# A change to a kernel

A Trainium2 kernel in Tile. Each change is traced through the code before it is run; then its result is given, and at the end why.

## The inputs

From the reference program:

~~~python
D_MODEL = 1024
BATCH = 1
SEQ = 256
DEPTH = 1
N_MIXERS = 2
EPS = 1e-6
ATT_Q_HEADS = 16
ATT_KV_HEADS = 4
ATT_GROUP = ATT_Q_HEADS // ATT_KV_HEADS
ATT_HEAD_DIM = 64
WINDOW = 128
ATT_BLOCK = 128
REL_BUCKETS = 32
REL_MAX_DIST = 128
RET_HEADS = 4
RET_QK_DIM = D_MODEL // RET_HEADS
RET_V_DIM = 2 * RET_QK_DIM
RET_CHUNK = 128
ROPE_BASE = 10000.0
FFN_HIDDEN = -(-8 * D_MODEL // (3 * 256)) * 256
DEPTH_2 = 2
GRID_W = 64
CTX_LEN = 256
LN_EPS = 1e-5
HEAD_DIM = 64
N_HEADS_A = D_MODEL // (2 * HEAD_DIM)
V_DIM = 2 * HEAD_DIM
QK_W = N_HEADS_A * 2 * HEAD_DIM
V_W = N_HEADS_A * V_DIM
ATTN_OUT = V_W
ATTN_SCALE = HEAD_DIM ** -0.5
Q_BLOCK = 128
ROPE_AXIS_PAIRS = HEAD_DIM // 4
CHUNK = 128
SGU_GROUPS = 4
SGU_W = D_MODEL // 2
SGU_GC = SGU_W // SGU_GROUPS
AB_IN = 2 * QK_W + V_W + 2 * SGU_W
AB_OUT = ATTN_OUT + SGU_W
AB_SPLITS = [QK_W, 2 * QK_W, 2 * QK_W + V_W, 2 * QK_W + V_W + SGU_W]
POOL_WINDOWS = (2, 4, 8, 16)
N_POOL_GROUPS = len(POOL_WINDOWS)
P_HEADS = 8
def setup_inputs(seed=0):
    out = dict(first_inputs(seed))
    for name, value in second_inputs(seed + 1).items():
        if name != "x":
            out[name + "_2"] = value
    return out
def setup_inputs(seed=0):
    import zlib
    import numpy as np
    out = dict(_drawn_inputs(seed))
    spreads = {}
    factors = {'att_sink': 64.0,
     'mix_norm_pre': 3.535,
     'mix_norm_post': 2.702,
     'ffn_norm_post': 3.246,
     'ada_b_2': 2.995,
     'diff_lam_2': 5.476,
     'diff_norm_g_2': 23.652,
     'sgu_ln_g_2': 22.225,
     'sgu_ln_b_2': 45.488,
     'sgu_b_2': 7.431,
     'pool_scale_2': 4.878}
    for name, (base, spread) in spreads.items():
        noise = np.random.default_rng([zlib.crc32(name.encode()), seed]).standard_normal(out[name].shape)
        drawn = base * np.exp(spread * noise) if base else spread * noise
        out[name] = __import__('jax').numpy.asarray(drawn.astype(out[name].dtype))
    for name, factor in factors.items():
        out[name] = (out[name] * factor).astype(out[name].dtype)
    return out
~~~

## The kernel

This version passes the check below. Parts that the changes do not touch are left out, as marked.

~~~python
import math
from contextlib import ExitStack
import numpy as np
import concourse.bass as bass
import concourse.tile as tile
from concourse import mybir
from concourse._compat import with_exitstack
F32 = mybir.dt.float32
F32R = mybir.dt.float32r
F16 = mybir.dt.float16
I32 = mybir.dt.int32
U32 = mybir.dt.uint32
AF = mybir.ActivationFunctionType
OP = mybir.AluOpType
AX = mybir.AxisListType.X
P = 128
D = 1024
KD = 8
NTOK = 256
FFT = 22
EPS = 1e-6
LN_EPS = 1e-5
ALPHA = 4.0 ** 0.25
LAM_INIT = 0.8 - 0.6 * math.exp(-0.3 * 0)
NEG = -3.0e38
GSC = 16384.0
PAIRS = [(a, 16 // (a + 1)) for a in range(16)]
NCAND = sum(n for _, n in PAIRS)
C_MPRE, C_MPOST, C_FPRE, C_FPOST = 0, 8, 16, 24
C_AB1, C_AB2 = 32, 80
C_LNG, C_LNB = 176, 208
C_DNG, C_SGUB, C_PSC = 240, 241, 245
NCOLS = 253
K_ID, K_REV, K_COS, K_SIN, K_CAND = 0, 128, 256, 384, 512
NK = 512 + 64
LOOK = 2
class _Weights:
    def __init__(self, plan, load, split):
        self.plan, self.load, self.split = plan, load, split
        self.raw, self.parts = {}, {}
        self.loaded = self.done = self.used = 0
    def load_to(self, n):
        while self.loaded < min(n, len(self.plan)):
            self.raw[self.loaded] = self.load(self.plan[self.loaded][1])
            self.loaded += 1
    def split_to(self, n):
        while self.done < min(n, len(self.plan)):
            self.load_to(self.done + 1)
            r = self.raw.pop(self.done)
            self.parts[self.done] = (r, None) if self.plan[self.done][2] == "raw" else self.split(
                r, self.plan[self.done][2])
            self.done += 1
            self.load_to(self.done + LOOK)
    def ahead(self, n):
        self.split_to(self.used + n)
    def use(self, key, look=LOOK):
        assert self.plan[self.used][0] == key, (self.plan[self.used][0], key)
        self.split_to(self.used + 1 + look)
        w = self.parts.pop(self.used)
        self.used += 1
        return w
def _plan(t):
# ... lines 63 to 66 left out
    p += [(("fo", k), t["ffn_out"][k], None) for k in range(FFT)]
    for g in AB_ORDER:
        p += [(("ab", g, k), t["ab_in"][g, k], None) for k in range(4)]
    p += [(("abo", k), t["ab_out"][k], None) for k in AB_OUT_ORDER]
# ... lines 71 to 76 left out
        def u(a, b):
            return [(("u", li, e), t["u"][li, e], None) for e in range(a, b)]
        def v(a, b, raw=()):
            return [(("v", li, e), t["v"][li, e], "raw" if e in raw else None) for e in range(a, b)]
        p += u(0, 112) + v(0, 16) + u(112, 128) + v(16, 64, V_RAW) + v(64, 128)
    return p
AB_ORDER = (2, 0, 6, 7, 3, 4, 1, 5)
AB_OUT_ORDER = (8, 9, 10, 11, 0, 1, 2, 3, 4, 5, 6, 7)
V_RAW = tuple(range(18, 60, 4))
@with_exitstack
def tile_two_blocks(ctx: ExitStack, tc: tile.TileContext, t: dict, taps=None):
# ... lines 88 to 90 left out
    const = ctx.enter_context(tc.tile_pool(name="const", bufs=1))
    p_t4 = ctx.enter_context(tc.tile_pool(name="t4", bufs=4))
    p_raw = ctx.enter_context(tc.tile_pool(name="raw", bufs=5))
    p_hi = ctx.enter_context(tc.tile_pool(name="hi", bufs=3))
    p_lo = ctx.enter_context(tc.tile_pool(name="lo", bufs=3))
    p_h = ctx.enter_context(tc.tile_pool(name="hT", bufs=1))
    p_big = ctx.enter_context(tc.tile_pool(name="big", bufs=7))
    p_s1 = ctx.enter_context(tc.tile_pool(name="s1", bufs=5))
    p_sm = ctx.enter_context(tc.tile_pool(name="sm", bufs=16))
    p_c8 = ctx.enter_context(tc.tile_pool(name="c8", bufs=6))
    p_pk = ctx.enter_context(tc.tile_pool(name="pk", bufs=1))
    ps_mm = ctx.enter_context(tc.tile_pool(name="mm", bufs=8, space=bass.MemoryType.PSUM))
    p_dr = ctx.enter_context(tc.tile_pool(name="dr", bufs=1, space=bass.MemoryType.DRAM))
    ctx.enter_context(tc.manual_schedule())
    adma = nc.scalar.dma_start
    vec, act, pool, pe, dma = nc.vector, nc.scalar, nc.gpsimd, nc.tensor, nc.sync.dma_start
    def tap(name, src, view=None):
        if name in taps:
            dma(out=taps[name] if view is None else view(taps[name]), in_=src)
    def tap_acc(name, acc):
        if name in taps:
            for i in range(4):
                y = s1(512)
                vec.tensor_copy(out=y, in_=acc[i])
                tap(name, y, lambda a, i=i: a[i // 2 * P:i // 2 * P + P, i % 2 * 512:i % 2 * 512 + 512])
    def mm(shape):
        n = int(np.prod(shape[1:]))
        v = ps_mm.tile([P, 512], F32, tag="mm", name="mm")[:, 0:n]
        return v.rearrange("p (a b) -> p a b", b=shape[2]) if len(shape) == 3 else v
    def t4(n=1024, dt=F32):
        b = p_t4.tile([P, 1024], F32, tag="t4", name="t4")
        return (b if dt == F32 else b.bitcast(dt))[:, 0:n]
    def s1(n=256, dt=F32):
        return p_s1.tile([P, 512], dt, tag="s1", name="s1")[:, 0:n]
    def sm(n):
        return p_sm.tile([P, 16], F32, tag="sm", name="sm")[:, 0:n]
    def c8():
        return p_c8.tile([P, 8], F32, tag="c8", name="c8")
    def big(dt=F32):
        return p_big.tile([P, 4096], dt, tag="big", name="big")
    def big_T(dt, n=16):
        b = big(dt).rearrange("p (k n) -> p k n", n=NTOK)
        return [b[:, i * n:(i + 1) * n, :] for i in range(16 // n)]
    def hT_tiles():
        return (p_h.tile([P, KD, NTOK], F32R, tag="hTh", name="hTh"),
                p_h.tile([P, KD, NTOK], F32R, tag="hTl", name="hTl"))
    def chunks_of(x):
        return [x[:, i // 2, (i % 2) * 512:(i % 2) * 512 + 512] for i in range(4)]
    def load(src):
        r = p_raw.tile([P, 1024], F32, tag="raw", name="raw")
        dma(out=r, in_=src)
        return r
    def hilo(src, hi, lo, eng=None):
        act.activation(out=hi, in_=src, func=AF.Copy)
        (eng or vec).tensor_tensor(out=lo, in0=src, in1=hi.bitcast(F32), op=OP.subtract)
    def split(r, eng):
        hi = p_hi.tile([P, 1024], F32R, tag="hi", name="hi")
        lo = p_lo.tile([P, 1024], F32R, tag="lo", name="lo")
        hilo(r, hi, lo, pool if eng == "pool" else vec)
        return hi, lo
    W = _Weights(_plan(t), load, split)
    def mm3(out, parts):
        n = len(parts)
        for i, (sh, sl, mh, ml) in enumerate(parts):
            pe.matmul(out, lhsT=sh, rhs=mh, start=(i == 0), stop=False)
            pe.matmul(out, lhsT=sh, rhs=ml, start=False, stop=False)
            pe.matmul(out, lhsT=sl, rhs=mh, start=False, stop=(i == n - 1))
    def gemm_t(out, w, hT):
        wh, wl = [x.rearrange("p (k c) -> p k c", c=P) for x in w]
        mm3(out, [(wh[:, k, :], wl[:, k, :], hT[0][:, k, :], hT[1][:, k, :]) for k in range(KD)])
# ... lines 161 to 163 left out
        for hf in halves:
# ... lines 165 to 174 left out
    TAIL = 2
    def gemm_rows(acc, sTs, keys, first=True, pumps=0):
        n = len(sTs)
        for k in range(n - TAIL):
            gemm_n(acc, sTs[k], W.use(keys[k]), first and k == 0, False)
            pump(pumps)
        return [(sTs[k], W.use(keys[k], n - k)) for k in range(n - TAIL, n)]
    def gemm_tail(acc, tail, hf):
        for i, (sT, w) in enumerate(tail):
            gemm_n(acc, sT, w, False, i == len(tail) - 1, (hf,))
    fill_q = []
    credit = [0.0]
    def fill(budget):
        credit[0] = min(credit[0] + budget, 3.0) if fill_q else 0.0
        while fill_q and credit[0] > 0:
            c, f = fill_q.pop(0)
            f()
            credit[0] -= c
    def fill_all():
        while fill_q:
            fill_q.pop(0)[1]()
    pending = []
    def pump(n):
        while n > 0 and pending:
            try:
                next(pending[0])
                n -= 1
            except StopIteration:
                pending.pop(0)
    def drain():
        pump(10 ** 6)
    mods = [const.tile([P, 48], F32, name=f"mod{i}") for i in range(4)]
    def ada(w, row, mod, bcol, chunks, group=8, loaded=None):
        chunks = list(chunks)
        nxt = None if loaded else load(w[chunks[0]])
        for i, j in enumerate(chunks):
            if loaded:
                r = loaded[i]
            else:
                r = nxt
                if i + 1 < len(chunks):
                    nxt = load(w[chunks[i + 1]])
            vec.scalar_tensor_tensor(out=r, in0=r, scalar=1.0, in1=row, op0=OP.mult, op1=OP.mult,
                                     accum_out=mod[:, j:j + 1])
            if j % group == group - 1:
                s = slice(j - group + 1, j + 1)
                vec.tensor_tensor(out=mod[:, s], in0=mod[:, s], in1=cols[:, bcol + s.start:bcol + s.stop], op=OP.add)
            yield
    def silu_row(row):
        act.activation(out=row, in_=row, func=AF.Silu)
        return row
    def row_of(col8):
        out = t4()
        for q in range(2):
            b = mm([P, 4, P])
            for i in range(4):
                pe.matmul(b[:, i, :], lhsT=col8[:, q * 4 + i:q * 4 + i + 1].to_broadcast([P, P]), rhs=ident,
                          start=True, stop=True)
            act.activation(out=out[:, q * 512:q * 512 + 512], in_=b.rearrange("p a b -> p (a b)"), func=AF.Copy)
        return out
    def row_dma(src):
        r = t4()
        dma(out=r, in_=src.partition_broadcast(P))
        return r
    def cmul(a, b):
        o = c8()
        vec.tensor_tensor(out=o, in0=a, in1=b, op=OP.mult)
        return o
    def fold(sc, sh, g=None, b=None):
        s = c8()
        if g is None:
            vec.tensor_scalar(out=s, in0=sc, scalar1=1.0, scalar2=None, op0=OP.add)
            return s, sh
        vec.scalar_tensor_tensor(out=s, in0=sc, scalar=1.0, in1=g, op0=OP.add, op1=OP.mult)
        if b is None:
            return s, sh
        o = c8()
        vec.scalar_tensor_tensor(out=o, in0=sc, scalar=1.0, in1=b, op0=OP.add, op1=OP.mult)
        vec.tensor_tensor(out=o, in0=o, in1=sh, op=OP.add)
        return s, o
    def T_banks(qs=range(4)):
        return {q: mm([P, 2, NTOK]) for q in qs}
    def T_half(bs, src, hf):
        for q, b in bs.items():
            for i in range(2):
                dc = q * 2 + i
                pe.transpose(b[:, i, hf * P:hf * P + P], src[:, hf, dc * P:dc * P + P], ident)
    def T_out(bs, sc, sh, dst, tapname=None, on_vec=(1, 3)):
        for q, b in bs.items():
            f = s1(512).rearrange("p (a b) -> p a b", b=NTOK)
            for i in range(2):
                dc = q * 2 + i
                a, o = sc[:, dc:dc + 1], sh[:, dc:dc + 1]
                if q in on_vec:
                    vec.tensor_scalar(out=f[:, i, :], in0=b[:, i, :], scalar1=a, scalar2=o, op0=OP.mult, op1=OP.add)
                else:
                    act.activation(out=f[:, i, :], in_=b[:, i, :], func=AF.Identity, scale=a, bias=o)
            if tapname:
                tap(tapname, f, lambda a, q=q: a[:, q * 2:q * 2 + 2, :])
            hilo(f, dst[0][:, q * 2:q * 2 + 2, :], dst[1][:, q * 2:q * 2 + 2, :])
    def rsqrt(out, var, eps, mul=1.0):
        n = out.shape[-1]
        v = sm(n)
        vec.tensor_scalar(out=v, in0=var, scalar1=mul, scalar2=eps, op0=OP.mult, op1=OP.add)
        pool.tensor_tensor(out=out, in0=v, in1=mhalf[:, 0:n], op=OP.pow)
    def rms_scale(chunks):
        ss = sm(2)
        for i in range(2):
            act.activation(out=s1(512), in_=chunks[i], func=AF.Square, scale=D ** -0.5, accum_out=ss[:, i:i + 1])
        v = sm(1)
        vec.scalar_tensor_tensor(out=v, in0=ss[:, 0:1], scalar=EPS, in1=ss[:, 1:2], op0=OP.add, op1=OP.add)
        r = sm(1)
        pool.tensor_tensor(out=r, in0=v, in1=mhalf[:, 0:1], op=OP.pow)
        return r
    def rms_mul(src, dst, hf, r):
        c, d = [chunks_of(z)[hf * 2:hf * 2 + 2] for z in (src, dst)]
        act.activation(out=d[0], in_=c[0], func=AF.Copy, scale=r)
        vec.tensor_scalar(out=d[1], in0=c[1], scalar1=r, scalar2=None, op0=OP.mult)
    def rms_half(src, dst, hf):
        rms_mul(src, dst, hf, rms_scale(chunks_of(src)[hf * 2:hf * 2 + 2]))
    def rms_rows(acc, row, hf):
        r = rms_scale(acc[hf * 2:hf * 2 + 2])
        y = [s1(512) for _ in range(2)]
        for i in range(2):
            vec.tensor_tensor(out=y[i], in0=acc[hf * 2 + i], in1=row[:, i * 512:i * 512 + 512], op=OP.mult)
        return y, r
    def rms_residual(yr, X, hf):
        y, r = yr
        for i, x in enumerate(chunks_of(X)[hf * 2:hf * 2 + 2]):
            vec.scalar_tensor_tensor(out=x, in0=y[i], scalar=r, in1=x, op0=OP.mult, op1=OP.add)
    def ln_stats(src):
        n = src.shape[-1]
        k = n // 512
        st_ = p_c8.tile([P, 2, 6], F32, tag="st", name="st")
        for i in range(k):
            vec.bn_stats(out=st_[:, i, :], in_=src[:, i * 512:i * 512 + 512])
        mv = sm(2)
        vec.bn_aggr(out=mv, in_=st_[:, 0:k, :])
        r = sm(1)
        rsqrt(r, mv[:, 1:2], LN_EPS)
        return mv[:, 0:1], r
    def ln_residual(acc, grow, X, n_out, hf):
        xc, nn = chunks_of(X), chunks_of(n_out)
        i = hf * 2
        for c in range(2):
            tmp = s1(512)
            vec.tensor_tensor(out=tmp, in0=acc[i + c], in1=grow[:, c * 512:c * 512 + 512], op=OP.mult)
            vec.scalar_tensor_tensor(out=xc[i + c], in0=xc[i + c], scalar=ALPHA, in1=tmp, op0=OP.mult, op1=OP.add)
        mu, r = ln_stats(X[:, hf, :])
        nb = sm(1)
        vec.scalar_tensor_tensor(out=nb, in0=mu, scalar=-1.0, in1=r, op0=OP.mult, op1=OP.mult)
        act.activation(out=nn[i + 1], in_=xc[i + 1], func=AF.Identity, scale=r, bias=nb)
        vec.tensor_scalar(out=nn[i], in0=xc[i], scalar1=r, scalar2=nb, op0=OP.mult, op1=OP.add)
    def affine(X, n, lgrow, lbrow, engines):
        for i, (xc, nn) in enumerate(zip(chunks_of(X), chunks_of(n))):
            s = slice((i % 2) * 512, (i % 2) * 512 + 512)
            e = engines[i]
            e.tensor_tensor(out=xc, in0=nn, in1=lgrow[:, s], op=OP.mult)
            e.tensor_tensor(out=xc, in0=xc, in1=lbrow[:, s], op=OP.add)
    cols = const.tile([P, NCOLS], F32, name="cols")
    kst = const.tile([P, NK], F32, name="kst")
    xn = big().rearrange("p (z s d) -> p z s d", z=2, s=2)
    X, N = xn[:, 0], xn[:, 1]
    xspill = p_dr.tile([NTOK, D], F32, name="xspill")
    crow = t4()
    dma(out=crow, in_=t["c"].partition_broadcast(P))
    mhalf = const.tile([P, 2], F32, name="mhalf")
# ... lines 342 to 349 left out
    def kv_load(k):
        dma(out=kvw[:, k * 1024:k * 1024 + 1024], in_=t["att_kv"][k])
# ... lines 352 to 360 left out
    first = ada(t["ada1"], crow, mod1, C_AB1, order, 2, early)
    next(first)
    ident = kst[:, K_ID:K_ID + P]
    rev = kst[:, K_REV:K_REV + P]
# ... lines 365 to 367 left out
    rb = const.tile([32, 16], F32, name="rb")
    sink = const.tile([P, 16], F32, name="sink")
    oh = t4(512)
    msk = t4(512)
    btab = p_dr.tile([16, 512], F32, name="btab")
# ... lines 373 to 375 left out
    adma(out=sink, in_=t["sink"].partition_broadcast(P))
    next(first)
    b = mm([P, 512])
    pe.matmul(b[0:16, :], lhsT=rb, rhs=oh[0:32, :], start=True, stop=True)
    bs = T_banks()
    for hf in range(2):
        rms_half(X, N, hf)
        T_half(bs, N, hf)
        next(first)
    vec.tensor_tensor(out=msk[0:16, :], in0=b[0:16, :], in1=msk[0:16, :], op=OP.add)
    dma(out=btab, in_=msk[0:16, :])
    hT = hT_tiles()
# ... lines 388 to 393 left out
    s1c = const.tile([P, 8], F32, name="s1c")
    for k2 in range(4):
        j = k2 * 2
        for _ in range(4):
            next(first, None)
        vec.scalar_tensor_tensor(out=s1c[:, j:j + 2], in0=mod1[:, 8 + j:10 + j], scalar=1.0,
                                 in1=cols[:, C_MPRE + j:C_MPRE + j + 2], op0=OP.add, op1=OP.mult)
        T_out({k2: bs[k2]}, s1c, mod1[:, 0:8], hT, "h1", ())
        wh, wl = split(kvw[:, k2 * 1024:k2 * 1024 + 1024], None)
        for kk in range(2):
            k = j + kk
# ... lines 405 to 418 left out
    def q_tile(j):
        b = mm([P, NTOK])
        gemm_t(b, W.use(("q", j), 1), hT)
        act.activation(out=qT[:, j, :], in_=b, func=AF.Copy, scale=0.125)
    for hf in range(2):
# ... lines 424 to 427 left out
        for hf in range(2):
# ... lines 429 to 431 left out
    for hf in range(2):
        pe.matmul(b[:, 1 - hf, :], lhsT=rev, rhs=kv[:, hf, 256:512], start=True, stop=True)
    act.activation(out=vR, in_=b, func=AF.Copy)
    pending.append(ada(t["ada1"], crow, mod1, C_AB1, range(16, 40)))
    oTh, oTl = big_T(F32R, 8)
    pT_all = big()
    pT_buf = [pT_all[:, 512 * i:512 * i + 512].rearrange("p (s q) -> p s q", q=NTOK) for i in range(8)]
    st = {}
    def a_scores(u):
# ... lines 441 to 446 left out
        for hf in range(2):
            pe.matmul(b[:, hf, :], lhsT=qT[pr, j, hf * P:hf * P + P], rhs=kT[pr, kt, :], start=True, stop=True)
        lg = s1(512).rearrange("p (s q) -> p s q", q=NTOK)
        for hf in range(2):
            vec.tensor_tensor(out=lg[:, hf, :], in0=b[:, hf, :],
                              in1=biases[head // 8][:, head % 8, P * hf:P * hf + NTOK], op=OP.add)
        m = sm(2)
        vec.tensor_reduce(out=m, in_=lg, axis=AX, op=OP.max)
        nm = sm(2)
        vec.tensor_scalar(out=nm, in0=m, scalar1=sk, scalar2=-1.0, op0=OP.max, op1=OP.mult)
        st["l", u] = lg, nm, sk
    def a_exp(u):
        lg, nm, sk = st.pop(("l", u))
        dn = sm(4)
        for hf in range(2):
            act.activation(out=lg[:, hf, :], in_=lg[:, hf, :], func=AF.Exp, bias=nm[:, hf:hf + 1],
                           accum_out=dn[:, hf:hf + 1])
        act.activation(out=dn[:, 2:4], in_=nm, func=AF.Exp, bias=sk)
        st["e", u] = lg, dn
    def a_norm(u):
        lg, dn = st.pop(("e", u))
        rc = sm(2)
        vec.tensor_tensor(out=rc, in0=dn[:, 0:2], in1=dn[:, 2:4], op=OP.add)
        vec.reciprocal(out=rc, in_=rc)
        vec.tensor_scalar(out=lg[:, 0, :], in0=lg[:, 0, :], scalar1=rc[:, 0:1], scalar2=None, op0=OP.mult)
        act.activation(out=lg[:, 1, :], in_=lg[:, 1, :], func=AF.Copy, scale=rc[:, 1:2])
        st["p", u] = lg
    def a_transpose(u):
        lg = st.pop(("p", u))
        b = mm([P, 2, NTOK])
        for s in range(2):
            for hf in range(2):
                pe.transpose(b[:, s, hf * P:hf * P + P], lg[:, hf, s * P:s * P + P], ident)
        pT = pT_buf[u % 8]
        act.activation(out=pT, in_=b, func=AF.Copy)
        st["t", u] = pT
    def a_values(u):
        j, par = divmod(u, 2)
        pT = st.pop(("t", u))
        if par == 0:
            st["o", j] = mm([P, NTOK])
        o = st["o", j]
        kvh = 2 * (j // 4) + par
        for s in range(2):
            pe.matmul(o[64 * par:64 * par + 64, :], lhsT=vR[:, s, kvh * 64:kvh * 64 + 64], rhs=pT[:, s, :],
                      start=(s == 0), stop=(s == 1))
    def a_out(j):
        hilo(st.pop(("o", j)), oTh[:, j, :], oTl[:, j, :])
    acc_o = []
    def o_tile(k):
        if k == 0:
            acc_o.extend(mm([P, 512]) for _ in range(4))
        gemm_n(acc_o, (oTh[:, k, :], oTl[:, k, :]), W.use(("o", k)), k == 0, False)
    for u in range(16 + 5):
        if u == 12:
            prow_c = cmul(mod1[:, 16:24], cols[:, C_MPOST:C_MPOST + 8])
        if 0 <= u - 1 < 16:
            a_norm(u - 1)
        if u < 16:
            a_scores(u)
        if u >= 5 and u % 2 == 1 and (u - 5) // 2 < 8:
            a_out((u - 5) // 2)
        if u % 2:
            W.ahead(2)
        if 0 <= u - 2 < 16:
            a_transpose(u - 2)
        if 0 <= u - 3 < 16:
            a_values(u - 3)
        if u < 16:
            a_exp(u)
        if u % 2 == 0 and u // 2 + 1 < 8:
            q_tile(u // 2 + 1)
        if u >= 16:
            o_tile(u - 16)
        pump(2 if u in (13, 17, 20) else 1)
    acc = acc_o
    prow = row_of(prow_c)
    tail = gemm_rows(acc, [(oTh[:, k, :], oTl[:, k, :]) for k in range(5, 8)], [("o", k) for k in range(5, 8)], False)
    bs = T_banks()
    gemm_tail(acc, tail, 0)
    gemm_tail(acc, tail, 1)
    yr = [rms_rows(acc, prow, 0)]
    rms_residual(yr[0], X, 0)
    drain()
    s2c, b2c = fold(mod1[:, 32:40], mod1[:, 24:32], cols[:, C_FPRE:C_FPRE + 8])
    yr.append(rms_rows(acc, prow, 1))
    r0 = rms_scale(chunks_of(X)[0:2])
    rms_residual(yr[1], X, 1)
    rms_mul(X, N, 0, r0)
    T_half(bs, N, 0)
    r1 = rms_scale(chunks_of(X)[2:4])
    W.ahead(1)
    rms_mul(X, N, 1, r1)
    T_half(bs, N, 1)
    W.ahead(2)
    tap("x1a", X, lambda a: a.rearrange("(s p) d -> p s d", p=P))
    hT = hT_tiles()
    T_out(bs, s2c, b2c, hT)
    cT = big_T(F32R, 8)
    CB = big()
    rp = [CB[:, 512 * i:512 + 512 * i] for i in range(4)]
    crow2 = CB[:, 2048:3072]
    ccrow = CB[:, 3072:4096]
    dma(out=ccrow, in_=t["c_ctx"].partition_broadcast(P))
    dma(out=crow2, in_=t["c_2"].partition_broadcast(P))
    for hf in range(2):
        dma(out=N[:, hf, :], in_=t["ctx"][hf * P:hf * P + P, :])
    mod2, mod3, modc = mods[1], mods[2], mods[3]
    pending.append(ada(t["ada2"][0], ccrow, modc, C_AB2, range(0, 16)))
    pending.append(ada(t["ada1"], crow, mod1, C_AB1, range(40, 48)))
    pending.append(ada(t["ada2"][0], crow2, mod2, C_AB2, range(0, 48)))
    uh, ul = big_T(F32R)[0], big_T(F32R)[0]
    uh2, ul2 = big_T(F32R, 8)
    uT = [(uh[:, j, :], ul[:, j, :]) if j < 16 else (uh2[:, j - 16, :], ul2[:, j - 16, :]) for j in range(FFT)]
    def ff_post(j, b):
        a = s1()
        act.activation(out=a, in_=b[:, 0, :], func=AF.Silu)
        u = s1()
        vec.tensor_tensor(out=u, in0=a, in1=b[:, 1, :], op=OP.mult)
        hilo(u, uT[j][0], uT[j][1])
    prev = None
    for j in range(FFT):
        b = mm([P, 2, NTOK])
        gemm_t(b[:, 0, :], W.use(("fi", j, 0)), hT)
        if j == 0:
            silu_row(ccrow)
            silu_row(crow2)
        if prev is not None:
            ff_post(*prev)
        pump(2 if j % 4 == 3 else 1)
        gemm_t(b[:, 1, :], W.use(("fi", j, 1)), hT)
        prev = (j, b)
        if j == 16:
            sc, sh = fold(modc[:, 8:16], modc[:, 0:8])
        if j >= 18:
            bs = T_banks([j - 18])
            for hf in range(2):
                T_half(bs, N, hf)
            T_out(bs, sc, sh, cT)
    ff_post(*prev)
    acc = [mm([P, 512]) for _ in range(4)]
    for k in range(FFT - 4):
        gemm_n(acc, uT[k], W.use(("fo", k)), k == 0, False)
        pump(1 if k % 4 else 0)
    prow = row_of(cmul(mod1[:, 40:48], cols[:, C_FPOST:C_FPOST + 8]))
    tail = gemm_rows(acc, uT[-4:], [("fo", k) for k in range(FFT - 4, FFT)], False, 1)
    sc, sh = fold(mod2[:, 8:16], mod2[:, 0:8])
    gemm_tail(acc, tail, 0)
    gemm_tail(acc, tail, 1)
    bs = T_banks()
    yr = rms_rows(acc, prow, 0)
    rms_residual(yr, X, 0)
    T_half(bs, X, 0)
    yr = rms_rows(acc, prow, 1)
    W.ahead(1)
    rms_residual(yr, X, 1)
    T_half(bs, X, 1)
    W.ahead(2)
    tap("block1", X, lambda a: a.rearrange("(s p) d -> p s d", p=P))
    hT = hT_tiles()
    T_out(bs, sc, sh, hT, "ab_hx")
    QB = big()
    qT = QB[:, 0:2048].rearrange("p (h n) -> p h n", n=NTOK)
    gv = QB[:, 2048:3072].rearrange("p (s c) -> p s c", c=512)
    gu = QB[:, 3072:4096].rearrange("p (s c) -> p s c", c=512)
    kT = big().rearrange("p (h n) -> p h n", n=512)
    vA = big().rearrange("p (s c) -> p s c", c=D)
    lam = const.tile([P, 4], F32, name="lam")
    def rope(o, hf):
        x3 = o.rearrange("p (g z f) -> p g z f", z=2, f=32)
        a, bb = x3[:, :, 0, :], x3[:, :, 1, :]
        cs = cosT[:, hf, 0:32].unsqueeze(1).to_broadcast([P, 8, 32])
        sn = sinT[:, hf, 0:32].unsqueeze(1).to_broadcast([P, 8, 32])
        r = t4(512)
        r3 = r.rearrange("p (g z f) -> p g z f", z=2, f=32)
        tb = s1(512).rearrange("p (z g f) -> p z g f", z=2, f=32)
        vec.tensor_tensor(out=tb[:, 0], in0=bb, in1=sn, op=OP.mult)
        vec.tensor_tensor(out=tb[:, 1], in0=a, in1=sn, op=OP.mult)
        vec.tensor_tensor(out=r3[:, :, 0, :], in0=a, in1=cs, op=OP.mult)
        vec.tensor_tensor(out=r3[:, :, 1, :], in0=bb, in1=cs, op=OP.mult)
        pool.tensor_tensor(out=r3[:, :, 0, :], in0=r3[:, :, 0, :], in1=tb[:, 0], op=OP.subtract)
        pool.tensor_tensor(out=r3[:, :, 1, :], in0=r3[:, :, 1, :], in1=tb[:, 1], op=OP.add)
        return r
    def nat_T(r, dst):
        b = mm([P, 4, P])
        for i in range(4):
            pe.transpose(b[:, i, :], r[:, i * P:i * P + P], ident)
        act.activation(out=dst, in_=b, func=AF.Copy)
    todo = []
    def do_next():
        if todo:
            todo.pop(0)()
    def ab_evac(gidx, o4):
        q4 = gidx % 2 * 4
        q5 = gidx % 2 * 512
        if gidx < 4:
            dst, off = (qT, 0) if gidx < 2 else (kT, 256)
            rs = {}
            def rot(hf):
                rs[hf] = rope(o4[hf], hf)
            def ctx_copy(hf):
                rs[2 + hf] = t4(512)
                act.activation(out=rs[2 + hf], in_=o4[2 + hf], func=AF.Copy)
            todo.append(lambda: rot(0))
            todo.append(lambda: rot(1))
            todo.append(lambda: [nat_T(rs[hf], dst[:, q4:q4 + 4, off + hf * P:off + hf * P + P]) for hf in range(2)])
            if gidx >= 2:
                todo.append(lambda: [ctx_copy(hf) for hf in range(2)])
                todo.append(lambda: [nat_T(rs[2 + hf], dst[:, q4:q4 + 4, hf * P:hf * P + P]) for hf in range(2)])
        elif gidx < 6:
            todo.insert(0, lambda: [act.activation(out=vA[:, (i + 2) % 4, q5:q5 + 512], in_=o4[i], func=AF.Copy)
                                 for i in range(4)])
        else:
            todo.append(lambda: [act.activation(out=(gu if gidx == 6 else gv)[:, hf, :], in_=o4[hf],
                                                func=AF.Gelu_apprx_tanh) for hf in range(2)])
    def ab_group(gidx, pumps=0):
        kvg = 2 <= gidx < 6
        if not kvg:
            do_next()
        o4 = [mm([P, 512]) for _ in range(4 if kvg else 2)]
        srcs = [(hT, 0, o4[0]), (hT, 1, o4[1])]
        if kvg:
            srcs = [(cT, 0, o4[2]), (cT, 1, o4[3])] + srcs
        def tile_mm(k2, w, srcs):
            wh, wl = w
            for (s, hf, o) in srcs:
                tk = slice(hf * P, hf * P + P)
                for kk in range(2):
                    k = k2 * 2 + kk
                    c = slice(kk * 512, kk * 512 + 512)
                    pe.matmul(o, lhsT=s[0][:, k, tk], rhs=wh[:, c], start=(k == 0), stop=False)
                    pe.matmul(o, lhsT=s[0][:, k, tk], rhs=wl[:, c], start=False, stop=False)
                    pe.matmul(o, lhsT=s[1][:, k, tk], rhs=wh[:, c], start=False, stop=(k == 7))
        for k2 in range(4):
            tile_mm(k2, W.use(("ab", gidx, k2)), srcs)
            for _ in range(len(srcs) // 2):
                do_next()
            pump(pumps)
        ab_evac(gidx, o4)
    def lam_prep():
        lamv = t4(256)
        dma(out=lamv, in_=t["diff_lam"].partition_broadcast(P))
        for i in range(2):
            vec.scalar_tensor_tensor(out=s1(64), in0=lamv[:, i * 128:i * 128 + 64], scalar=1.0,
                                     in1=lamv[:, i * 128 + 64:i * 128 + 128], op0=OP.mult, op1=OP.mult,
                                     accum_out=lam[:, i:i + 1])
        act.activation(out=lam[:, 0:2], in_=lam[:, 0:2], func=AF.Exp)
        vec.tensor_tensor(out=lam[:, 2:3], in0=lam[:, 0:1], in1=lam[:, 1:2], op=OP.subtract)
        vec.tensor_scalar(out=lam[:, 3:4], in0=lam[:, 2:3], scalar1=LAM_INIT, scalar2=-1.0, op0=OP.add, op1=OP.mult)
    dng = const.tile([P, 1], F32, name="dng")
    vec.tensor_scalar(out=dng, in0=cols[:, C_DNG:C_DNG + 1], scalar1=1.0 - LAM_INIT, scalar2=None, op0=OP.mult)
    c1 = big_T(F32R)[0]
    cat = {}
    for i in range(4):
        cat[i] = (c1[:, i, :], c1[:, 8 + i, :])
        cat[8 + i] = (c1[:, 4 + i, :], c1[:, 12 + i, :])
    def gate_steps():
        sws = s1(512).rearrange("p (g c) -> p g c", c=P)
        dma(out=sws, in_=t["sgu_w"])
        ln = ccrow
        dma(out=ln, in_=t["sgu_ln"].partition_broadcast(P))
        yield
        for hf in range(2):
            mu, rs = ln_stats(gv[:, hf, :])
            vec.tensor_scalar(out=gv[:, hf, :], in0=gv[:, hf, :], scalar1=mu, scalar2=rs, op0=OP.subtract, op1=OP.mult)
            pool.tensor_tensor(out=gv[:, hf, :], in0=gv[:, hf, :], in1=ln[:, 0:512], op=OP.mult)
            pool.tensor_tensor(out=gv[:, hf, :], in0=gv[:, hf, :], in1=ln[:, 512:1024], op=OP.add)
        yield
        for hf in range(2):
            b = mm([P, 4, P])
            for g in range(4):
                pe.matmul(b[:, g, :], lhsT=sws[:, g, :], rhs=gv[:, hf, g * P:g * P + P], start=True, stop=True)
            for g in range(4):
                vec.scalar_tensor_tensor(out=gu[:, hf, g * P:g * P + P], in0=b[:, g, :],
                                         scalar=cols[:, C_SGUB + g:C_SGUB + g + 1],
                                         in1=gu[:, hf, g * P:g * P + P], op0=OP.add, op1=OP.mult)
            yield
        for g2 in range(2):
            b = mm([P, 2, NTOK])
            for i in range(2):
                g = g2 * 2 + i
                for hf in range(2):
                    pe.transpose(b[:, i, hf * P:hf * P + P], gu[:, hf, g * P:g * P + P], ident)
            s = slice(4 + g2 * 2, 6 + g2 * 2)
            hilo(b, c1[:, s, :], c1[:, 8 + s.start:8 + s.stop, :])
            yield
    while len(pending) > 1:
        pump(1)
    pending.append(ada(t["ada2"][1], crow2, mod3, C_AB2 + 48, range(0, 8)))
    for gidx, pumps in zip(AB_ORDER, (2, 0, 1, 1, 2, 2, 1, 2)):
        ab_group(gidx, pumps)
        if gidx == 7:
            gate = gate_steps()
            todo.extend([lambda: next(gate, None)] * 6)
    lam_prep()
    while todo:
        do_next()
    drain()
    def d_scores(u):
        h, hf = divmod(u, 2)
        e2 = t4()
        e = [e2[:, 0:512], e2[:, 512:1024]]
        ms, bk = [], []
        for m in range(2):
            b = mm([P, 512])
            pr = slice(64 * m, 64 * m + 64)
            pe.matmul(b, lhsT=qT[pr, h, hf * P:hf * P + P], rhs=kT[pr, h, :], start=True, stop=True)
            bk.append(b)
        mx = sm(2)
        for m in range(2):
            vec.tensor_reduce(out=mx[:, m:m + 1], in_=bk[m], axis=AX, op=OP.max)
        vec.tensor_scalar(out=mx, in0=mx, scalar1=-0.125, scalar2=None, op0=OP.mult)
        st["s", u] = e, bk, mx
    def d_exp(u):
        e, bk, mx = st.pop(("s", u))
        dn = sm(2)
        for m in range(2):
            act.activation(out=e[m], in_=bk[m], func=AF.Exp, bias=mx[:, m:m + 1], scale=0.125,
                           accum_out=dn[:, m:m + 1])
        st["e", u] = e, dn
    def d_mix(u):
        e, dn = st.pop(("e", u))
        rc = sm(2)
        vec.reciprocal(out=rc, in_=dn)
        vec.tensor_tensor(out=rc[:, 1:2], in0=rc[:, 1:2], in1=lam[:, 3:4], op=OP.mult)
        vec.tensor_scalar(out=e[1], in0=e[1], scalar1=rc[:, 1:2], scalar2=None, op0=OP.mult)
        vec.scalar_tensor_tensor(out=e[0], in0=e[0], scalar=rc[:, 0:1], in1=e[1], op0=OP.mult, op1=OP.add)
        st["p", u] = e[0]
    def d_transpose(u):
        p = st.pop(("p", u))
        b = mm([P, 4, P])
        for s in range(4):
            pe.transpose(b[:, s, :], p[:, s * P:s * P + P], ident)
        aT = rp[u % 4].rearrange("p (s q) -> p s q", q=P)
        act.activation(out=aT, in_=b, func=AF.Copy)
        st["t", u] = aT
    def d_values(u):
        h, hf = divmod(u, 2)
        aT = st.pop(("t", u))
        if hf == 0:
            st["o", h] = mm([P, 4, P])
        ob = st["o", h]
        for s in range(4):
            pe.matmul(ob[:, hf, :], lhsT=aT[:, s, :], rhs=vA[:, s, h * P:h * P + P], start=(s == 0), stop=(s == 3))
    def d_rms(h):
        ob = st["o", h]
        ss = sm(2)
        jk = s1()
        for z in range(2):
            act.activation(out=jk[:, 0:P], in_=ob[:, z, :], func=AF.Square, accum_out=ss[:, z:z + 1])
        r = sm(2)
        rsqrt(r, ss, LN_EPS, 1.0 / P)
        st["r", h] = r
    def d_on(h):
        ob, r = st["o", h], st.pop(("r", h))
        on = s1()
        for z in range(2):
            vec.tensor_scalar(out=on[:, z * P:z * P + P], in0=ob[:, z, :], scalar1=r[:, z:z + 1], scalar2=None,
                              op0=OP.mult)
        st["n", h] = on
    def d_out(h):
        on = st.pop(("n", h))
        b = st.pop(("o", h)).rearrange("p a b -> p (a b)")[:, 256:512]
        for z in range(2):
            pe.transpose(b[:, z * P:z * P + P], on[:, z * P:z * P + P], ident)
        f = s1()
        vec.tensor_scalar(out=f, in0=b, scalar1=dng, scalar2=None, op0=OP.mult)
        hilo(f, cat[h][0], cat[h][1])
    acc = None
    c2 = big_T(F32R)[0]
    for i in range(4):
        cat[4 + i] = (c2[:, i, :], c2[:, 4 + i, :])
    ab_out = list(AB_OUT_ORDER)
    for u in range(16 + 7):
        if u == 16:
            grow = row_of(mod2[:, 16:24])
        if u < 16:
            d_scores(u)
        if 0 <= u - 1 < 16:
            d_mix(u - 1)
        if u < 16:
            d_exp(u)
        for _ in range((2, 2, 2, 1, 1, 1, 1)[u - 16] if u >= 16 else 0):
            if acc is None:
                acc = [mm([P, 512]) for _ in range(4)]
            k = ab_out.pop(0)
            gemm_n(acc, cat[k], W.use(("abo", k)), k == 8, False)
        if 0 <= u - 2 < 16:
            d_transpose(u - 2)
        if 0 <= u - 3 < 16:
            d_values(u - 3)
        if u >= 5 and u % 2 == 1 and (u - 5) // 2 < 8:
            d_on((u - 5) // 2)
        if u >= 4 and u % 2 == 0 and (u - 4) // 2 < 8:
            d_rms((u - 4) // 2)
        if u >= 6 and u % 2 == 0 and (u - 6) // 2 < 8:
            d_out((u - 6) // 2)
    tail = gemm_rows(acc, [cat[k] for k in ab_out], [("abo", k) for k in ab_out], False)
    iota4 = const.tile([P, P, 4], F16, name="iota4")
    iota_f = s1(512)
    dma(out=iota_f, in_=t["iota"])
    vec.tensor_copy(out=iota4, in_=iota_f.rearrange("p (i n) -> p i n", n=4))
    def peer(li, hT, mod, before_a, ada_next):
        A = {}
        qhb, scr = big(), big()
        qh = qhb.rearrange("p (g n) -> p g n", n=NTOK)
        sc_ = scr.rearrange("p (s g k) -> p s g k", g=16, k=P)
        keys = []
        for i in range(2):
            kt_ = t4()
            dma(out=kt_, in_=t["keys"][li][:, i * 1024:i * 1024 + 1024])
            keys.append(kt_.rearrange("p (g k) -> p g k", k=P))
        top_t = t4()
        tv = top_t[:, 0:512].rearrange("p (r k) -> p r k", k=16)
        ti = top_t[:, 512:1024].bitcast(U32).rearrange("p (r k) -> p r k", k=16)
        tops = {}
        pk16 = p_pk.tile([P, 4, NTOK], F16, tag="pk16", name="pk16")
        def grp(g):
            return A[g].rearrange("p (i n) -> p i n", n=NTOK)
        def q_group(g):
            b = mm([P, NTOK])
            gemm_t(b, W.use(("wq", li, g)), hT)
            return b
        def q_evac(g, b):
            act.activation(out=qh[:, g, :], in_=b, func=AF.Copy)
        def s_group(g):
            b = mm([P, 2, P])
            for hf in range(2):
                pe.matmul(b[:, hf, :], lhsT=qh[:, g, hf * P:hf * P + P], rhs=keys[g // 8][:, g % 8, :],
                          start=True, stop=True)
            act.activation(out=sc_[:, :, g, :], in_=b, func=AF.Copy)
            fill_q.append((2.1, lambda: top16([(sc_[:, hf, g, :], tv[:, hf * 16 + g, :], ti[:, hf * 16 + g, :])
                                               for hf in range(2)])))
        def top16(rows):
            for o in (0, 8):
                for s, v, i in rows:
                    vec.max(out=v[:, o:o + 8], in_=s)
                for s, v, i in rows:
                    vec.max_index(out=i[:, o:o + 8], in_max=v[:, o:o + 8], in_values=s)
                if o == 0:
                    for s, v, i in rows:
                        vec.match_replace(out=s, in_to_replace=v[:, 0:8], in_values=s, imm_value=NEG)
        cs = qhb[:, 512:512 + 16 * NCAND].rearrange("p (h c) -> p h c", c=NCAND)
        ci = qhb[:, 1536:1536 + 16 * NCAND].rearrange("p (h c) -> p h c", c=NCAND)
        bpf = qhb[:, 2560:2816].rearrange("p (h k) -> p h k", k=16)
        idx = qhb[:, 2816:3072]
        i12 = qhb[:, 3072:3584]
        gt = qhb[:, 3584:3840].rearrange("p (h k) -> p h k", k=16)
        def cands(part):
            tv4 = tv.rearrange("p (h z) k -> p h z k", z=2)
            tif = qhb[:, 0:512]
            ti4 = tif.rearrange("p (h z k) -> p h z k", z=2, k=16)
            if part == 0:
                tops["b"] = t4()
                vec.tensor_copy(out=tif, in_=ti.rearrange("p r k -> p (r k)"))
                vec.tensor_scalar(out=ti4[:, :, 0, :], in0=ti4[:, :, 0, :], scalar1=float(P), scalar2=None, op0=OP.mult)
            dst, src, eng = ((cs, tv4, vec), (ci, ti4, pool))[part]
            off = 0
            for a in range(9):
                n = PAIRS[a][1] if a < 8 else 8
                x, y = ((src[:, :, 1, 0:n], src[:, :, 0, a:a + 1]) if a < 8 else (src[:, :, 0, 8:16], src[:, :, 1, 0:1]))
                eng.tensor_tensor(out=dst[:, :, off:off + n], in0=x, in1=y.to_broadcast([P, 16, n]), op=OP.add)
                off += n
        def bs_bp():
            b = tops["b"]
            return (b[:, 0:256].rearrange("p (h k) -> p h k", k=16),
                    b[:, 256:512].bitcast(U32).rearrange("p (h k) -> p h k", k=16))
        def best(h):
            bs, bp = bs_bp()
            top16([(cs[:, i, :], bs[:, i, :], bp[:, i, :]) for i in (h, h + 1)])
        def eq_of(h):
            o = (h % 4) * 800
            return scr[:, o:o + 800].rearrange("p (k c) -> p k c", c=NCAND)
        def pick_eq(h):
            bs, bp = bs_bp()
            if h == 0:
                vec.tensor_copy(out=bpf, in_=bp)
            eq = eq_of(h)
            vec.tensor_tensor(out=eq, in0=bpf[:, h, :].unsqueeze(2).to_broadcast([P, 16, NCAND]),
                              in1=cand_iota.unsqueeze(1).to_broadcast([P, 16, NCAND]), op=OP.is_equal)
            pool.tensor_tensor(out=eq, in0=eq, in1=ci[:, h, :].unsqueeze(1).to_broadcast([P, 16, NCAND]), op=OP.mult)
        def pick_sum(h):
            vec.tensor_reduce(out=idx[:, h * 16:h * 16 + 16], in_=eq_of(h), axis=AX, op=OP.add)
        def gates():
            bs, bp = bs_bp()
            vec.tensor_tensor(out=gt, in0=bs, in1=bs[:, :, 0:1].to_broadcast([P, 16, 16]), op=OP.subtract)
            act.activation(out=gt, in_=gt, func=AF.Exp)
        def decode():
# ... lines 935 to 941 left out
            dn = sm(16)
            vec.tensor_reduce(out=dn, in_=gt, axis=AX, op=OP.add)
            vec.reciprocal(out=dn, in_=dn)
            vec.scalar_tensor_tensor(out=gt, in0=gt, scalar=GSC, in1=dn.unsqueeze(2).to_broadcast([P, 16, 16]),
                                     op0=OP.mult, op1=OP.mult)
        def picks_T():
            for q, src in enumerate([i12[:, 0:256], i12[:, 256:512], gt.rearrange("p h k -> p (h k)")]):
                b = mm([P, NTOK])
                for hf in range(2):
                    pe.transpose(b[:, hf * P:hf * P + P], src[:, hf * P:hf * P + P], ident)
                act.activation(out=pk16[:, q, :], in_=b, func=AF.Copy)
                if q == 2:
                    vec.tensor_tensor(out=pk16[:, 3, :], in0=b, in1=pk16[:, 2, :], op=OP.subtract)
        def queue_topk():
            fill_q.append((2.0, lambda: cands(0)))
            fill_q.append((0.5, lambda: cands(1)))
            for h in range(0, 16, 2):
                fill_q.append((1.4, lambda h=h: best(h)))
            fill_q.append((0.3, gates))
            for h in range(18):
                fill_q.append((1.8, lambda h=h: [h < 16 and pick_eq(h), h >= 2 and pick_sum(h - 2)]))
            fill_q.append((2.5, decode))
            fill_q.append((0.5, picks_T))
        held = {}
        def g_hot(c, n0):
            sl = slice(n0, n0 + 8)
            def v(q):
                return pk16[:, q, sl].rearrange("p (a n) -> p a n", n=4).unsqueeze(2)
# ... lines 970 to 981 left out
        def g_mm(c, n0):
            o2, oh_, ol_ = held.pop(("hot", n0))
            b = mm([P, 8, 64])
            for n in range(8):
                a, m = divmod(n, 4)
                pe.matmul(b[:, n, :], lhsT=o2[:, a, :, m], rhs=oh_[:, a, :, m], start=True, stop=False)
                pe.matmul(b[:, n, :], lhsT=o2[:, a, :, m], rhs=ol_[:, a, :, m], start=False, stop=True)
            held["g", n0] = b
        def g_mult(c, n0):
            b = held.pop(("g", n0))
            for gg in range(4):
                ag = grp(c * 4 + gg)[:, :, n0:n0 + 8]
                vec.scalar_tensor_tensor(out=ag, in0=b[:, :, gg * 16:gg * 16 + 16].rearrange("p n i -> p i n"),
                                         scalar=1.0 / GSC, in1=ag, op0=OP.mult, op1=OP.mult)
        def queue_g(c):
            def step(i):
                if i >= 1 and i <= 32:
                    g_mm(c, (i - 1) * 8)
                if i < 32:
                    g_hot(c, i * 8)
                if i >= 2:
                    g_mult(c, (i - 2) * 8)
            for i in range(34):
                fill_q.append((1.9, lambda i=i: step(i)))
        a_post = []
        def a_tile(e):
            w = W.use(("u", li, e))
            if e % 2 == 0:
                held["a"] = mm([P, 2, NTOK])
            gemm_t(held["a"][:, e % 2, :], w, hT)
            while a_post:
                a_post.pop(0)()
            if e % 2 == 1:
                g, o, b = e // 16, (e % 16) - 1, held.pop("a")
                if g not in A:
                    A[g] = big()
                a_post.append(lambda: act.activation(out=grp(g)[:, o:o + 2, :], in_=b, func=AF.Gelu_apprx_tanh))
        def a_flush():
            while a_post:
                a_post.pop(0)()
        def w_pair(e2):
            w = grp(e2 // 8)[:, (e2 % 8) * 2:(e2 % 8) * 2 + 2, :]
            wh = s1(512, F32R).rearrange("p (a n) -> p a n", n=NTOK)
            wl = s1(512, F32R).rearrange("p (a n) -> p a n", n=NTOK)
            hilo(w, wh, wl)
            held["w", e2] = wh, wl
        def v_tile(e, nxt=True):
# ... lines 1029 to 1037 left out
            if nxt and e % 2 == 0 and e + 2 < P:
                held_next.append(e // 2 + 1)
            if e < P - TAIL:
                gemm_n(acc, sT, w, e == 0, False)
                if e % 2 == 0 and held_next:
                    w_pair(held_next.pop())
            else:
                tail.append((sT, w))
        held_next, tail = [], []
        prev = None
# ... lines 1048 to 1070 left out
        if ada_next is not None:
            pending.append(ada_next())
        for e in range(16):
            v_tile(e, e < 14)
            pump(e % 2)
        for e in range(112, 128):
            a_tile(e)
            pump(e % 2)
        a_flush()
        queue_g(1)
# ... lines 1081 to 1084 left out
        for e in range(64, 128):
# ... lines 1086 to 1092 left out
            if e < 112:
                pump(1)
        return acc, xn, grow, tail
    def layer_tail(li, acc, tail, grow, mod, xn, after, ada_next=None):
# ... lines 1097 to 1104 left out
        for hf in range(2):
# ... lines 1106 to 1110 left out
        def before_a():
            affine(X, n, *rows, [pool] * 4)
            dma(out=xspill.rearrange("(s p) d -> p s d", p=P), in_=X)
        acc, xn, grow, tail = peer(li, hT, mod, before_a, ada_next)
# ... lines 1115 to 1119 left out
        for hf in range(2):
# ... lines 1121 to 1123 left out
    def crow_next():
        row = row_dma(t["c_2"])
        silu_row(row)
        yield from ada(t["ada2"][1], row, mod3, C_AB2 + 48, range(8, 48))
    banks = {}
    def to_pool(hf, n):
        if hf == 0:
            banks.update(T_banks())
        T_half(banks, n, hf)
        W.ahead(1 + hf)
    xn, rows = layer_tail(0, acc, tail, grow, mod2, xn, to_pool, crow_next)
    X, N = xn[:, 0], xn[:, 1]
# ... lines 1136 to 1140 left out
    PB = big()
# ... lines 1142 to 1148 left out
    tail = gemm_rows(acc, [(hT[0][:, k, :], hT[1][:, k, :]) for k in range(8)], [("pi", k) for k in range(8)])
    affine(X, N, *rows, [pool] * 4)
    gemm_tail(acc, tail, 0)
    gemm_tail(acc, tail, 1)
    act.activation(out=zc[0], in_=acc[0], func=AF.Copy)
    vec.tensor_copy(out=zc[1], in_=acc[1])
    mb = [mm([P, 2, NTOK]) for _ in range(4)]
    act.activation(out=zc[2], in_=acc[2], func=AF.Copy)
    vec.tensor_copy(out=zc[3], in_=acc[3])
# ... lines 1158 to 1167 left out
    for q in range(2):
        wh, wl = [x.rearrange("p (g k e) -> p g k e", k=2, e=NTOK) for x in W.use(("pg", q))]
        for gg in range(2):
            g = q * 2 + gg
            b = mm([P, 2, NTOK])
            for et in range(2):
                es = slice(et * P, et * P + P)
                mm3(b[:, et, :], [(wh[:, gg, k, es], wl[:, gg, k, es], mTh[:, g * 2 + k, :], mTl[:, g * 2 + k, :])
                                  for k in range(2)])
            gb.append((g, b))
    for g, b in gb:
        f = s1(512).rearrange("p (a n) -> p a n", n=NTOK)
# ... lines 1180 to 1185 left out
    tail = gemm_rows(acc, [(gTh[:, k, :], gTl[:, k, :]) for k in range(8)], [("po", k) for k in range(8)])
    xn, rows = layer_tail(1, acc, tail, grow, mod3, xn, lambda hf, n: None)
    X, N = xn[:, 0], xn[:, 1]
    affine(X, N, *rows, [vec, vec, pool, vec])
    for i, xc in enumerate(chunks_of(X)):
        dma(out=t["out"][i // 2 * P:i // 2 * P + P, i % 2 * 512:i % 2 * 512 + 512], in_=xc)
def _t5_bucket(rel):
    n = np.abs(rel)
    nf = np.maximum(n, 1).astype(np.float32)
    large = 8 + (np.log(nf / np.float32(8)) / np.float32(math.log(128 / 8)) * np.float32(8)).astype(np.int32)
    large = np.minimum(large, 15)
    return np.where(rel > 0, 16, 0) + np.where(n < 8, n, large)
def _shape_constants():
# ... lines 1199 to 1203 left out
    col = np.tile(np.arange(64, dtype=f), 4)
# ... lines 1205 to 1222 left out
    iota = np.tile(np.repeat(np.arange(P), 4).astype(f), (P, 1))
    return {"iota": iota, "kst": kst, "relhot": relhot, "band": band}
def _layout(i):
    def tT(w, n):
        return w.reshape(KD, P, n, P).transpose(2, 1, 0, 3).reshape(n, P, 1024)
    def colv(v):
        return v.reshape(-1, P).T
# ... lines 1230 to 1262 left out
def kernel(**inputs):
# ... lines 1264 to 1268 left out
    for name, a in arrays.items():
        t[name] = nc.dram_tensor(f"in_{name}_dram", a.shape, mybir.dt.from_np(a.dtype), kind="ExternalInput").ap()
    t["out"] = nc.dram_tensor("out_0_dram", (NTOK, D), F32, kind="ExternalOutput").ap()
# ... lines 1272 to 1276 left out
~~~

## The check

Each version is built for the chip and then run in the instruction-level simulator with its race detector on. The run must end, and the outputs must be finite and agree with the reference within bounds. A version can fail by a data race, a semaphore race, a deadlock, NaN or inf, wrong values, a read of memory that it has not written, or a refusal by the build. The simulator fills memory that was never written with NaN and refuses most reads of bytes that still belong to an earlier tile. Tile gives a tile its slot at its first write; tiles of one tag take their slots in the order in which the code first writes them, while other ready work may be reordered; a deadlock over slots is found when the kernel is built.

## Change 1, to the kernel above

~~~diff
--- before.py
+++ after.py
@@ -649,7 +649,8 @@
                 act.activation(out=rs[2 + hf], in_=o4[2 + hf], func=AF.Copy)
             todo.append(lambda: rot(0))
             todo.append(lambda: rot(1))
-            todo.append(lambda: [nat_T(rs[hf], dst[:, q4:q4 + 4, off + hf * P:off + hf * P + P]) for hf in range(2)])
+            todo.append(lambda: nat_T(rs[0], dst[:, q4:q4 + 4, off:off + P]))
+            todo.append(lambda: nat_T(rs[1], dst[:, q4:q4 + 4, off + P:off + 2 * P]))
             if gidx >= 2:
                 todo.append(lambda: [ctx_copy(hf) for hf in range(2)])
                 todo.append(lambda: [nat_T(rs[2 + hf], dst[:, q4:q4 + 4, hf * P:hf * P + P]) for hf in range(2)])
@@ -681,7 +682,7 @@
             tile_mm(k2, W.use(("ab", gidx, k2)), srcs)
             for _ in range(len(srcs) // 2):
                 do_next()
-            pump(pumps)
+            pump(int((k2 + 1) * pumps) - int(k2 * pumps))
         ab_evac(gidx, o4)
     def lam_prep():
         lamv = t4(256)
@@ -709,9 +710,9 @@
         for hf in range(2):
             mu, rs = ln_stats(gv[:, hf, :])
             vec.tensor_scalar(out=gv[:, hf, :], in0=gv[:, hf, :], scalar1=mu, scalar2=rs, op0=OP.subtract, op1=OP.mult)
-            pool.tensor_tensor(out=gv[:, hf, :], in0=gv[:, hf, :], in1=ln[:, 0:512], op=OP.mult)
-            pool.tensor_tensor(out=gv[:, hf, :], in0=gv[:, hf, :], in1=ln[:, 512:1024], op=OP.add)
-        yield
+            vec.tensor_tensor(out=gv[:, hf, :], in0=gv[:, hf, :], in1=ln[:, 0:512], op=OP.mult)
+            vec.tensor_tensor(out=gv[:, hf, :], in0=gv[:, hf, :], in1=ln[:, 512:1024], op=OP.add)
+            yield
         for hf in range(2):
             b = mm([P, 4, P])
             for g in range(4):
@@ -733,11 +734,11 @@
     while len(pending) > 1:
         pump(1)
     pending.append(ada(t["ada2"][1], crow2, mod3, C_AB2 + 48, range(0, 8)))
-    for gidx, pumps in zip(AB_ORDER, (2, 0, 1, 1, 2, 2, 1, 2)):
+    for gidx, pumps in zip(AB_ORDER, (1, .5, .5, .5, 2, 2, .5, 2)):
         ab_group(gidx, pumps)
         if gidx == 7:
             gate = gate_steps()
-            todo.extend([lambda: next(gate, None)] * 6)
+            todo.extend([lambda: next(gate, None)] * 7)
     lam_prep()
     while todo:
         do_next()
~~~

### Trace

**Step 1. The hunks.**
- Hunk 1, `ab_evac`: one queued lambda with two `nat_T` calls becomes two lambdas. Touches `todo`, the t4 tiles `rs[0]` and `rs[1]`, one mm bank per `nat_T`, and `dst` (`qT` or `kT`).
- Hunk 2, `ab_group`: `pump(pumps)` becomes a difference of two `int(...)`. Touches the raw tiles and mod columns of `ada`.
- Hunk 3, `gate_steps`: two elementwise ops move from `pool` to `vec`, and the `yield` moves into the `hf` loop. Touches `gv` and `ln` (which is `ccrow`).
- Hunk 4: new pump numbers, and 7 gate entries where there were 6.

**Step 2. Do the split slices cover the same columns?** Before: `off + hf * P:off + hf * P + P`. For `kT`, off = 256 gives 256:384 and 384:512; the new slices `off:off + P` and `off + P:off + 2 * P` give the same. For `qT`, off = 0 gives 0:128 and 128:256. The names `rs`, `dst`, `q4`, `off` are locals of one `ab_evac` call, so a later group cannot rebind them. `rs[0]` and `rs[1]` are set by the two `rot` entries ahead in the list. The slices agree.

**Step 3. The queue by hand.** Each `ab_evac` call for groups 0 to 3 adds one more entry, so consumption shifts. A kv group pops 2 per tile (8); another pops 1 before its allocation and 1 per tile (5). Order 2, 0, 6, 7, 3, 4, 1, 5.
- Group 2: 4 banks, queue empty; leaves rot0, rot1, nat0, nat1, ctx, natc.
- Group 0: rot0 pops first, so 3 banks remain held, plus 2 = 5. Then rot1, nat0, nat1, ctx; natc stays. Old list was empty here. Adds rot0, rot1, nat0, nat1.
- Group 6: natc pops first, with two short-lived banks beside `o4` of group 0; 2 + 2 after allocation. Then rot0, rot1, nat0, nat1. Adds the `gu` Gelu.
- Group 7: the Gelu pops. Adds the `gv` Gelu, then 7 gate entries.
- Group 3: 2 + 4 = 6 banks. Tile 0: Gelu, gate 1. Tile 1: gates 2, 3. Tile 2: gates 4, 5. Tile 3: gates 6, 7. That is exactly 8 pops. Adds six entries.
- Group 4: 4 held + 4 new = 8 banks, examined next. Tile 0: rot0, rot1. Tile 1: nat0, nat1. Tile 2: ctx, natc. The `vA` copy is then put in front of an empty list.
- Group 1: the copy frees 4; adds four entries.
- Group 5: 2 + 4 = 6; rot0, rot1, nat0, nat1; the `vA` copy runs in `while todo`.

**Step 4. Can the mm pool (8 slots) deadlock in group 4?** All four `o4` of group 3 are still held when group 4 writes its four. The gate banks are evacuated by instructions emitted in group 3, so 8 slots suffice. Next come rot0 and rot1, whose `rope` reads release two banks, with no new bank needed. nat0 and nat1 then take at most those two, and their Copy follows each directly. ctx frees two more before natc asks for two. Every release needed is emitted before the write that needs it. Closed by the order `rot(0)`, `rot(1)`, `nat_T(rs[0]...)`.

**Step 5. t4, 4 slots.** Group 2 or 3 uses two tiles for `rope` and two for `ctx_copy`, and the first two are last read in nat0 and nat1, before ctx. The moved case is natc of group 2, now in group 6. It is popped before group 0's rot0 writes a new tile, so at most 4 are live even across that boundary. `crow` had its last read in the mod1 chunks, which are finished before the groups.

**Step 6. The first-write order of the `big` tiles.** `kT` is first written by nat0 in group 0; `QB` by nat0 of group 0's entries, now group 6 tile 2; `c1` by gate 6 in group 3; `vA` at the start of group 1. Live: `xn`, `cT`, `CB`, `kT`, `QB`, `c1`, `vA` = 7 of 7. `uh`, `ul` and the shared `uh2` tile were last read by the FFN output matmuls. The order and the number fit.

**Step 7. Do 7 calls finish the gate?** Yields: 1 after the DMAs, 2 in the `ln_stats` loop, 2 in the matmul loop, 2 in the transpose loop, total 7. Call 1 issues the DMAs; 2 and 3 normalise hf 0 and 1; 4 and 5 multiply; 6 and 7 transpose and write `c1`. The seventh call runs through the last `hilo`, so `cat[4..]`-independent entries `cat[8..11]` are all written before the first `("abo", 8)` use. Six calls would have lost the last; seven do not.

**Step 8. Vector in place of GpSimd.** Operands `gv[:, hf, :]`, `ln[:, 0:512]`, `ln[:, 512:1024]` are F32 [P, 512] in SBUF, all from partition 0. The Trainium skill warns of two SBUF inputs starting in different quadrants; these share one. `ln` is written by the DMA of call 1, one entry earlier, and Tile orders the read after it. Can Vector now stall in a cycle on that DMA? It sits on the sync queue behind weight loads. Those hold 2 unsplit weights plus one `ada` prefetch, 3 of 5 raw slots, and their releases precede it. The old contents of `ccrow` were read by the modc `ada`, already drained. No cycle.

The neighbours on Vector are the `tensor_scalar` before (writer of `gv`, a dependency Tile tracks) and, in hf 1, `bn_stats` on another slice. `sws` in s1 stays live from call 1 to call 5, and nothing else in group 3 takes an s1 tile.

**Step 9. The fractional pumps.** For .5: k2 = 0 gives 0 − 0 = 0; k2 = 1 gives 1 − 0 = 1; k2 = 2 gives 1 − 1 = 0; k2 = 3 gives 2 − 1 = 1. For 1 it gives 1 each, for 2 it gives 2 each. Integers, so `while n > 0` is exact. Sum: 4 + 2 + 2 + 2 + 8 + 8 + 2 + 8 = 36, against 44.

Before the groups: 22 + 5 in the first FFN loop, 13 + 2 in the second, 42 in all. modc takes 16, mod1 8, mod2 18. Left: 30 + 8 = 38, so two mod3 chunks fall to `drain()`, which comes before `row_of(mod2[:, 16:24])` and any mod3 use. `crow2` is `CB[:, 2048:3072]`; `rp` covers 0:2048, so `d_transpose` does not touch it. In `drain` the raw tiles are 2 weights + `r` + `nxt` = 4 of 5.

**Step 10. Weighing.** No step ended in a fault. The riskiest new access is nat0 and nat1 taking the two mm banks in group 4, closed by rot0 and rot1 releasing them first. The left-out `gemm_n` and `_plan` are not altered. The forecast is that the version passes.

Verdict before the run: it passes the check (chance of passing: 95 in 100).

### Result

The version passed the check.

## Why change 1 passed

A near version deadlocked:

~~~text
DeadlockException: Deadlock detected!
Tile mm_4224 (needed by I-4225, InstMatmult from kernel.py::731) is waiting for a slot of tag 'mm' (without tag= or offset=, a tile's tag is its name) of pool 'mm' (bufs=8); all of that tag's slots are held by mm_3989, mm_3990, mm_3991, mm_3992, mm_4190, mm_4191, mm_4192, mm_4193.
Tile raw_4249 (needed by I-4250, InstDMACopy from kernel.py::141) is waiting for a slot of tag 'raw' (without tag= or offset=, a tile's tag is its name) of pool 'raw' (bufs=5); all of that tag's slots are held by raw_4142, raw_4187, raw_4198, raw_4239, raw_4242.
[cut]
~~~

From that version to this one:

~~~diff
--- before.py
+++ after.py
@@ -714,5 +714,4 @@
             vec.tensor_tensor(out=gv[:, hf, :], in0=gv[:, hf, :], in1=ln[:, 512:1024], op=OP.add)
             yield
-        yield
         for hf in range(2):
             b = mm([P, 4, P])
@@ -740,5 +739,5 @@
         if gidx == 7:
             gate = gate_steps()
-            todo.extend([lambda: next(gate, None)] * 8)
+            todo.extend([lambda: next(gate, None)] * 7)
     lam_prep()
     while todo:
~~~

The fullest point of the projection phase is group 4. Group 3 leaves four `mm` banks held, and `ab_group(4)` writes four more, so all 8 slots are taken. The next queued entry must not ask for a bank and put work that waits on it ahead of the Vector reads that free one.

In the passing version it is rot0. Group 3 pops 2 entries per tile over 4 tiles, 8 in all: the Gelu and seven gate calls. `gate_steps` has 1 + 2 + 2 + 2 = 7 yields, so `* 7` finishes it exactly there. Tile 0 of group 4 then pops rot0 and rot1, whose `rope` reads release two banks before either `nat_T` asks.

The near version had one more `yield` and `* 8`. Its fourth call did nothing, and the eighth, with the last two transposed blocks, slipped into group 4 ahead of rot0. Its `mm([P, 2, NTOK])` is mm_4224: counted from the hunk that starts at line 714, `kernel.py::731` is the `pe.transpose` of that loop, and the message shows all slots held by mm_3989 to mm_3992 (likely group 3) and mm_4190 to mm_4193 (likely group 4). rot0 could not overtake, likely because that call's `hilo` subtract is ahead of it on Vector. The raw wait is likely a consequence.

The deciding rule, a tile waits until its tag has a free slot, is in the message; the order comes from the code.

On a chip. No chip run of this version is shown, and a pass in the simulator leaves that open.

The trace in hindsight. The forecast was right. Step 3 decided it, counting "exactly 8 pops" in group 3 against the Gelu and seven gate calls; Step 4 used that to show that the full pool is first relieved by rot0 and rot1. Step 7's seven yields are the other half, and the near version's extra one shows how narrow the margin is.

The recounted totals hold: 36 pumps against 44, 42 before the groups, 38 chunks left, two for `drain()`.

The pass settles the `mm`, t4 and `big` slot doubts, at the build, and, for the simulator, the read of `ccrow`. Step 6's last read of `uh`, `ul` and `uh2` rests on left-out lines, the body of `gemm_n`.

To carry over. When a change adds or removes yields or entries in a queue of deferred steps, count the pops per group again. At the point where every PSUM slot is held, check that the next entry popped frees a bank before any entry asks for one.
